# A change to a kernel

A Trainium2 kernel in raw Bass. Each change is traced through the code before it is run; then its result is given, and at the end why.

## The inputs

From the reference program:

~~~python
D_MODEL = 1024
BATCH = 1
SEQ = 512
DEPTH = 1
MLA_HEADS = 8
MLA_NOPE = 64
MLA_ROPE = 32
MLA_QK = MLA_NOPE + MLA_ROPE
MLA_V = 64
MLA_W = MLA_HEADS * MLA_V
MLA_Q_RANK = 256
MLA_KV_RANK = 128
ROPE_THETA = 10000.0
Q_BLOCK = 128
RWKV_HEADS = 8
RWKV_N = 64
RWKV_W = RWKV_HEADS * RWKV_N
DECAY_LORA = 64
AAA_LORA = 64
GATE_LORA = 128
MIX_W = MLA_W + RWKV_W
MLA_IN = MLA_Q_RANK + MLA_KV_RANK + MLA_ROPE
RWKV_IN = 3 * RWKV_W + DECAY_LORA + AAA_LORA + GATE_LORA
IN_W = MLA_IN + RWKV_IN
N_GROUPS = 4
EXPERTS_PER_GROUP = 8
N_EXPERTS = N_GROUPS * EXPERTS_PER_GROUP
TOP_K = 2
D_EXPERT = 256
NORM_EPS = 1e-6
LNX_EPS = 64e-5
DEPTH_2 = 2
DA_HEADS = 4
DA_QK_DIM = 64
DA_V_DIM = 2 * DA_QK_DIM
RET_HEADS = 4
RET_QK_DIM = 64
RET_V_DIM = 64
RET_CHUNK = 128
SC_WIDTH = 256
SC_GROUPS = 4
CONV_W = 3
D_FF = 2816
REL_BUCKETS = 32
REL_MAX_DIST = 128
EPS = 1e-6
N_BRANCH = 3
DA_QK_W = DA_HEADS * 2 * DA_QK_DIM
DA_V_W = DA_HEADS * DA_V_DIM
RET_QK_W = RET_HEADS * RET_QK_DIM
def setup_inputs(seed=0):
    out = dict(first_inputs(seed))
    for name, value in second_inputs(seed + 1).items():
        if name != "x":
            out[name + "_2"] = value
    return out
def setup_inputs(seed=0):
    import zlib
    import numpy as np
    out = dict(_drawn_inputs(seed))
    spreads = {}
    factors = {'g_cq': 2.941,
     'rw_w2': 2.778,
     'rw_k_k': 4.054,
     'rw_k_a': 4.206,
     'rw_lnx_g': 3.236,
     'rw_lnx_b': 3.528,
     'b_group': 4.934,
     'b_expert': 3.555,
     'b_gate_2': 8.0,
     'da_q_norm_g_2': 8.0,
     'da_k_norm_g_2': 8.0,
     'da_lambda_2': 3.966,
     'da_subln_g_2': 5.196,
     'ret_norm_g_2': 7.346,
     'sc_conv_b_2': 8.0,
     'ffn_conv_b_2': 8.0}
    for name, (base, spread) in spreads.items():
        noise = np.random.default_rng([zlib.crc32(name.encode()), seed]).standard_normal(out[name].shape)
        drawn = base * np.exp(spread * noise) if base else spread * noise
        out[name] = __import__('jax').numpy.asarray(drawn.astype(out[name].dtype))
    for name, factor in factors.items():
        out[name] = (out[name] * factor).astype(out[name].dtype)
    return out
~~~

## The kernel

This version passes the check below. Parts that the changes do not touch are left out, as marked.

~~~python
import itertools
from contextlib import ExitStack
import numpy as np
import concourse.bass as bass
from concourse import mybir
F32 = mybir.dt.float32
F32R = mybir.dt.float32r
I32 = mybir.dt.int32
ALU = mybir.AluOpType
ACT = mybir.ActivationFunctionType
AX = mybir.AxisListType
P = 128
T = 512
NT = T // P
# ... lines 15 to 18 left out
HM, NOPE, ROPE = 8, 64, 32
QK = NOPE + ROPE
QR, KVR = 256, 128
HR, RN = 8, 64
RW = HR * RN
# ... lines 24 to 26 left out
EXP_NEG_HALF = 0.6065306597126334
# ... lines 28 to 39 left out
R = 6
# ... lines 41 to 72 left out
SHIFT_ORDER = [0, 1, 2, 3, 4, 5, 12, 13, 6, 7, 8, 9, None, 10, None, 11]
AHEAD = 2
# ... lines 75 to 82 left out
def ends_pair(unit):
    return unit[0] % 2 == 1 and unit[1] == NT - 1
# ... lines 85 to 131 left out
def rwkv_order():
    pieces = iter(EARLY_PIECES)
    def early(segment):
        yield segment
        for _ in range(EARLY_AFTER.get(segment, 0)):
# ... lines 137 to 139 left out
    for c in range(3):
        scan = rwkv_scan(c)
        for segment in rwkv_prepare(c + 1):
            yield from early(segment)
            part = (segment[0], segment[2]) if segment[0] in ("cross", "grow") else segment[0]
            for _ in range(STEPS_BEHIND.count(part)):
                yield from early(next(scan))
            for _ in NORM_BEHIND.get(part, ()):
# ... lines 148 to 153 left out
ROWS_FIRST = ("rows", 0, 0)
LAST_EVEN_VALUES = NT * (HM - 1) + AHEAD + 1
def behind_rows():
    order = rwkv_order()
    assert next(order) == ROWS_FIRST
    return order
def rwkv_jobs(part, c, n):
    if part == "early":
        return [f"wq{c}"] if n == (WITH_LATENT.get(c, 4), 0) else []
    if part == "latent":
        return [f"wp{c}"] if n[0] == 0 else []
    blocks = [f"m{x}{c}_{hh}" for x in PRODUCTS for hh in range(2)]
    return {"rows": [f"ru{c}", f"ra{c}"], "decay": [f"rkk{c}"], "bonus": [f"rb{c}", f"rg{c}"], "late": [],
            "mix": [], "root": [], "factors": [], "hats": [], "masks": [], "others": [], "landed": [],
            "turned": [f"rt{c}_{x}" for x in "vbka"], "first": blocks[0:4], "second": blocks[4:],
            "keyed": [f"rwk{c}"], "cross": [f"ix{c}_{n}"], "grow": [f"iy{c}_{n}"] + ([f"iz{c}_{n}"] if n != 32 else []),
            "read": [f"rta{c}_{pp}" for pp in range(2)],
            "step": [f"cu{c}_{n}", f"cy{c}_{n}"] + ([f"cs{c}_{n}"] if n < NCH - 1 else []), "state": [],
            "mean": [f"gm{c}"], "spread": [f"gv{c}"], "output": []}[part]
def job_names():
    a = ["win0", "ssq1"]
    a += [f"win{m}" for m in range(1, 4)]
    a += ["cqss", "ckvss", "win4", "win5"]
    a += [f"vm{i}" for i in range(NT)] + ["krp"]
    for h in range(HM):
        begun = [[f"win{m}" for m, k in head_steps(h, half) if k == 0] for half in range(2)]
        a += [f"q{h}"] + ([f"k{h}"] if h % 2 == 0 else []) + begun[0] + [f"qss{h}", f"kss{h}"] + begun[1]
    units = [(h, i) for h in range(HM) for i in range(NT)]
    for n in range(len(units) + AHEAD + 1):
        if n < len(units):
# ... lines 184 to 196 stand in the diff
    a += ["wo0", "wo1", "route"] + [f"wo{m}" for m in range(2, 8)]
    a += ["tsum", "lt"] + [f"ht{i}_{x}" for i in range(NT - 1) for x in range(2)]
    a += ["pos"] + [f"ht{NT - 1}_{x}" for x in range(2)] + ["ssq2", "px0", "px1", "rw", "pxt0", "pxt1"]
    m = []
    for p in range(NPAIR):
# ... lines 202 to 204 left out
        m += ([f"bias{BIAS_BESIDE.index(p)}"] if p in BIAS_BESIDE else []) + [f"md{n}_{p}" for n in range(2)]
# ... lines 206 to 213 left out
    for n in range(len(dunits)):
        l += ["ds%d_%d_0" % dunits[n], "ds%d_%d_1" % dunits[n]] + ([HALVES[n // 2]] if n % 2 == 0 else [])
        if n >= AHEAD:
            l.append("dt%d_%d" % dunits[n - AHEAD])
        if n > AHEAD and dunits[n - AHEAD - 1][1] == NT - 1:
            l.append("do%d" % dunits[n - AHEAD - 1][0])
        l += AMID.get(n, [])
# ... lines 221 to 230 left out
def build(nc, ts_, out):
# ... lines 232 to 241 left out
    last_user = {"A": [f"win{m}" for m in range(18)] + [f"wo{m}" for m in range(8)],
# ... lines 243 to 262 left out
    A1, nA1 = offsets(P1_COLS)
    W1, nW1 = offsets(W1_COLS)
    A2, nA2 = offsets(P2_COLS)
    with ExitStack() as ctx:
# ... lines 267 to 282 left out
        with nc.sbuf_tensor("early", [P, nCE + nA1 + nW1], F32) as early:
# ... lines 284 to 287 left out
        p1 = early[:, nCE:nCE + nA1]
        w1 = early[:, nCE + nA1:nCE + nA1 + nW1]
        with nc.sbuf_tensor("arena", [P, ARENA], F32) as arena:
# ... lines 291 to 319 left out
        def cc(name, p=slice(0, P), n=None):
            for tile, table in ((matrices, CM), (cst, C), (early, CE)):
                if name in table:
                    o, w = table[name]
                    return tile[p, o:o + (n or w)]
        def par(t, tab, name, i=0, n=1, p=slice(0, P)):
            o, _ = tab[name]
            return t[p, o + i:o + i + n]
# ... lines 328 to 341 left out
            def filled(self, job):
                b, n = self.use(job)
                return FULL[JOB[job][0]][b], n + 1
            def taken(self, job):
                b, n = self.use(job)
                return FREE[JOB[job][0]][b], n + 1 + (JOB[job][0] == "F")
# ... lines 348 to 350 left out
            def nth(self, name, n=1):
                return ev(name), n + self.l * PER[name] if name in PER else n
# ... lines 353 to 357 left out
            def takes(self, job):
                ended.append((job, "free"))
                return FREE[JOB[job][0]][JOB[job][1] % BANKS[JOB[job][0]]]
            def tells(self, name):
                posts[name] = posts.get(name, 0) + 1
                return ev(name)
            def chained(self):
                self.n += 1
                return self.chain
# ... lines 367 to 370 left out
        def bank_of(job):
            return bank[JOB[job][1] % BANKS[JOB[job][0]]]
        V, S, G = nc.vector, nc.scalar, nc.gpsimd
        def tt(o, a, b, op):
            return V.tensor_tensor(o, a, b, op)
        def ts(o, a, s1, s2, op0, op1=None):
            return V.tensor_scalar(o, a, s1, s2, op0, op1) if op1 is not None else V.tensor_scalar(o, a, s1, None, op0)
        def stt(o, a, s, b, op0, op1):
            return V.scalar_tensor_tensor(out=o, in0=a, scalar=s, in1=b, op0=op0, op1=op1)
        def act_(o, i, f, bias=0.0, scale=1.0, accum=None):
            if f == ACT.Copy:
                return S.activation(o, i, f)
            kw = {} if accum is None else {"accum_out": accum}
            if isinstance(bias, float) and bias != 0.0:
                bias = small[0:o.shape[0], BIAS[bias]:BIAS[bias] + 1]
            return S.activation(o, i, f, bias=bias, scale=scale, **kw)
# ... lines 387 to 390 left out
        def log_exp_tables():
            tables(LOG_EXP_TABLES)
        def exp_tanh_tables():
            tables(EXP_TANH_TABLES)
        def log_of(sc, o, ps, eps, scale=1.0):
            act_(o, ps, ACT.Ln, eps, scale).then_inc(sc.chained(), 1)
# ... lines 397 to 403 left out
        RS_ = 516
        RAW = arena[:, 0:14 * RS_].rearrange("p (n w) -> p n w", n=14)
# ... lines 406 to 409 left out
        VT1, PT1, S1, TM = ch(o_, 4), ch(o_ + 2048, 4), ch(o_ + 4096, 2), ch(o_ + 5120, 6)
        SU = [S1[:, 0, :], S1[:, 1, :], COS[:, 0, :], SIN[:, 0, :]]
        OM = [Q1[:, 2 * p, :] for p in range(4)]
        KG, KROT = PT1[:, 1, :], PT1[64:96, 2, :]
        def unit_col(kind, n):
            at_ = 16 + 4 * ("max", "neg", "sum", "inv").index(kind) + n % 4
            return small[:, at_:at_ + 1]
        names = ["LW", "A", "KK", "KP", "B", "SQ", "RS", "L", "EL", "ENL", "ELX", "YS", "GL", "GS", "GR"]
        names += [f"{n}{q}" for q in range(2) for n in ("RT", "TKV", "TKB", "TKK", "TI", "MB", "MR", "KV", "RD", "BON", "G")]
        W = {n: arena[:, m0 + 512 * i:m0 + 512 * (i + 1)] for i, n in enumerate(names)}
# ... lines 420 to 423 left out
        W.update(YB=W["GS"], MT=W["LW"], TT=W["A"], TKA=W["KK"], KH=W["KK"], KT=W["KP"], BT=W["B"], XX=W["SQ"], MK=W["RS"],
# ... lines 425 to 433 left out
        units1 = [(h, i) for h in range(HM) for i in range(NT)]
        ident = cc("ident")
# ... lines 436 to 447 left out
        OUT_SQUARES = [TM[:, 2, :], TM[:, 3, :], TM[:, 4, :], TM[:, 0, :]]
        UQ_SPREAD = arena[:, 3200:3200 + 2 * HM * P].rearrange("p (n w) -> p n w", n=2 * HM)
# ... lines 450 to 454 left out
            pe.e.wait_ge(slot_full[s % R], 16 * loads_before(s))
            return (SPARE_OUT[m] if m in SPARE_OUT else ring[:, s % R, :]).rearrange("p (k n) -> p k n", k=TPS)
        def latent_half(pe, m, ks):
# ... lines 458 to 466 stand in the diff
            if ks[-1] == WITH_LATENT.get(m, 4) - 1:
                i.then_inc(pe.fills(f"wp{m}"), 1)
        def pe_A(pe):
            e = pe.e
            def project(m, ks=range(KD)):
                if m >= SPLIT_FROM:
                    return project_split(m, ks)
                if ks[0] == 0:
# ... lines 475 to 478 left out
                    if m >= 5:
                        pe.e.wait_ge(*pe.emptied(f"win{m}"))
                w = ring[:, m % R, :].rearrange("p (k n) -> p k n", k=TPS)
                ps = bank_of(f"win{m}")
# ... lines 483 to 489 left out
                if ks[-1] == KD - 1:
                    i.then_inc(pe.fills(f"win{m}"), 1)
            def project_split(m, ks):
                r = split_slot(m)
                wh, wl = (ring_low[:, r + x, :].rearrange("p (k n) -> p k n", k=TPS) for x in (1, 0))
                if ks[0] == 0:
                    pe.e.wait_ge(*pe.nth("in_split", splits_before(m)))
                    pe.e.wait_ge(*pe.emptied(f"win{m}"))
                ps = bank_of(f"win{m}")
# ... lines 499 to 502 left out
                if ks[-1] == KD - 1:
                    i.then_inc(pe.fills(f"win{m}"), 1)
# ... lines 505 to 507 left out
            mm(bank_of("ssq1")[:, :], cc("ones"), Q1[:, 0, :], start=True, stop=True).then_inc(pe.fills("ssq1"), 1)
# ... lines 509 to 511 left out
            for c in range(2):
                pe.e.wait_ge(*pe.nth("cqsq", c + 1))
                i = mm(ps[:, :], cc("ones"), TM[:, c, :], start=c == 0, stop=c == 1)
# ... lines 515 to 517 left out
            mm(ps[:, :], cc("ones"), TM[:, 2, :], start=True, stop=True).then_inc(pe.fills("ckvss"), 1)
# ... lines 519 to 529 left out
            mm(bank_of("krp")[0:QK, :], cc("perm96", slice(0, QK), QK), KG[0:QK, :], start=True, stop=True).then_inc(pe.fills("krp"), 1)
            pe.e.wait_ge(*pe.nth("in_split", 1))
            for h in range(HM):
# ... lines 533 to 537 left out
                if h % 2 == 0:
                    pe.e.wait_ge(*pe.emptied(f"k{h}"))
                    mm(bank_of(f"k{h}")[:, :], par(w1, W1, "uk", h * NOPE, 2 * NOPE), CQ[:, 2, :], start=True, stop=True).then_inc(pe.fills(f"k{h}"), 1)
                for m, k in head_steps(h, 0):
                    project_split(m, [k])
                for j, x in enumerate("qk"):
# ... lines 544 to 546 left out
                    mm(bank_of(f"{x}ss{h}")[:, :], cc("ones", slice(0, QK)), TM[0:QK, j, :], start=True, stop=True).then_inc(pe.fills(f"{x}ss{h}"), 1)
                for m, k in head_steps(h, 1):
                    project_split(m, [k])
            def scores(n):
                h, i_ = units1[n]
# ... lines 552 to 558 left out
            def turn(n):
                h, i_ = units1[n]
                pe.e.wait_ge(*pe.emptied(f"mt{h}_{i_}"))
                ps = bank_of(f"mt{h}_{i_}")
# ... lines 563 to 565 left out
                i.then_inc(pe.fills(f"mt{h}_{i_}"), 1)
            def mo(job, heads):
                if heads[0] % 2 == 0:
                    pe.e.wait_ge(*pe.emptied(job))
# ... lines 570 to 576 stand in the diff
                if heads[-1] % 2:
                    i.then_inc(pe.fills(job), 1)
            def output_sums(cs):
                if cs[0] == 0:
                    pe.e.wait_ge(*pe.emptied("moss"))
                for c in cs:
                    pe.e.wait_ge(*pe.nth("mosq", c + 1))
                    i = mm(bank_of("moss")[:, :], cc("ones"), OUT_SQUARES[c], start=c == 0, stop=c == 3)
                if cs[-1] == 3:
                    i.then_inc(pe.fills("moss"), 1)
            for n in range(len(units1) + AHEAD + 1):
                if n < len(units1):
# ... lines 589 to 604 stand in the diff
                rwkv_pe(pe, part, c, n)
            def route(k):
                pe.e.wait_ge(*pe.taken(f"wo{k}"))
                if k == 0:
                    pe.e.wait_ge(*pe.emptied("route"))
                    pe.e.wait_ge(*pe.nth("route_w", KD))
                i = mm(bank_of("route")[0:36, :], par(p1, A1, "w_route", k * 36, 36), X[:, k, :], start=k == 0, stop=k == KD - 1)
# ... lines 612 to 625 left out
            for i_ in range(NT):
                i = mm(bank_of("tsum")[:, i_:i_ + 1], R2[:, i_ * P:(i_ + 1) * P], cc("ones")[:, 0:1], start=True, stop=True)
# ... lines 628 to 630 left out
            for i_ in range(NT):
                i = mm(bank_of("lt")[:, i_ * 36:i_ * 36 + 36], CT[0:36, 0, i_ * P:(i_ + 1) * P], cc("ident", slice(0, 36), 36), start=True, stop=True)
# ... lines 633 to 657 left out
            mm(bank_of("ssq2")[:, :], cc("ones"), R2, start=True, stop=True).then_inc(pe.fills("ssq2"), 1)
# ... lines 659 to 680 left out
        PTs = [PT1, ch(m0, 4)]
        def rwkv_pe(pe, part, c, n):
            e, q = pe.e, c % 2
            if part == "rows":
                pe.e.wait_ge(*pe.emptied(f"ru{c}"))
# ... lines 686 to 689 left out
                mm(bank_of(f"ru{c}")[:, :], w2a2[0:64, cw], RAW[0:64, 12, 1:513], start=True, stop=True).then_inc(pe.fills(f"ru{c}"), 1)
                pe.e.wait_ge(*pe.emptied(f"ra{c}"))
                mm(bank_of(f"ra{c}")[:, :], w2a2[64:128, cw], RAW[64:128, 12, 1:513], start=True, stop=True).then_inc(pe.fills(f"ra{c}"), 1)
            elif part == "decay":
                pe.e.wait_ge(*pe.emptied(f"rkk{c}"))
                pe.e.wait_ge(*pe.nth("kksq", c + 1))
                mm(bank_of(f"rkk{c}")[:, :], cc("blk64"), W["SQ"], start=True, stop=True).then_inc(pe.fills(f"rkk{c}"), 1)
            elif part == "bonus":
                pe.e.wait_ge(*pe.emptied(f"rb{c}"))
                pe.e.wait_ge(*pe.nth("rkr", c + 1))
                mm(bank_of(f"rb{c}")[:, :], cc("blk64"), W["YB"], start=True, stop=True).then_inc(pe.fills(f"rb{c}"), 1)
# ... lines 701 to 703 left out
                mm(bank_of(f"rg{c}")[:, :], par(w1, W1, "g2", c * P, P), RAW[:, 13, 1:513], start=True, stop=True).then_inc(pe.fills(f"rg{c}"), 1)
# ... lines 705 to 816 left out
            elif part == "mean":
                pe.e.wait_ge(*pe.emptied(f"gm{c}"))
                pe.e.wait_ge(*pe.taken(f"cy{c}_{NCH - 1}"))
                mm(bank_of(f"gm{c}")[:, :], cc("blk64"), W["YS"], start=True, stop=True).then_inc(pe.fills(f"gm{c}"), 1)
            elif part == "spread":
                pe.e.wait_ge(*pe.emptied(f"gv{c}"))
                pe.e.wait_ge(*pe.nth("gnsq", c + 1))
                mm(bank_of(f"gv{c}")[:, :], cc("blk64"), W["GS"], start=True, stop=True).then_inc(pe.fills(f"gv{c}"), 1)
# ... lines 825 to 836 left out
        def act_A(sc):
# ... lines 838 to 848 left out
            inverse_root(TM[:, 5, :]).then_inc(sc.takes("ssq1"), 1)
            for m in range(3):
                sc.e.wait_ge(*sc.taken(f"win{m}"))
                act_(TM[:, m, :], CQ[:, m, :], ACT.Square).then_inc(sc.tells("cqsq"), 1)
# ... lines 853 to 855 left out
            log_exp_tables()
            def feature_out(m):
                sc.e.wait_ge(*sc.filled(f"win{m}"))
                ps = bank_of(f"win{m}")
                act_(RAW[:, m - 6, 1:513], ps[:, :], ACT.Copy).then_inc(sc.takes(f"win{m}"), 1)
            for j, (x, n, k) in enumerate((("cqss", QR, 3), ("ckvss", KVR, 4))):
                sc.e.wait_ge(*sc.filled(x))
                ps = bank_of(x)
                log_of(sc, TM[:, k, :], ps[:, :], EPS, 1.0 / n)
                sc.e.wait_ge(sc.chain, sc.n)
                inverse_root(TM[:, k, :]).then_inc(sc.takes(x), 1)
# ... lines 867 to 870 left out
            for h in range(HM):
# ... lines 872 to 876 left out
                for j, x in enumerate("qk"):
# ... lines 878 to 886 left out
                    act_(TM[0:w, j, :], (Q1 if x == "q" else K1)[0:w, h, :], ACT.Square).then_inc(sc.tells("qksq"), 1)
                for j, x in enumerate("qk"):
# ... lines 889 to 893 left out
                    log_of(sc, TM[0:w, 2 + j, :], ps[0:w, :], EPS, 1.0 / QK)
                    sc.e.wait_ge(sc.chain, sc.n)
                    inverse_root(TM[0:w, 2 + j, :]).then_inc(sc.takes(f"{x}ss{h}"), 1)
                for half in range(2):
                    for m, k in head_steps(h, half):
                        if k == KD - 1:
                            feature_out(m)
# ... lines 901 to 906 stand in the diff
                w = (i_ + 1) * P
                s = SU[n % 4][:, 0:w]
                act_(s, s, ACT.Exp, bias=unit_col("neg", n), accum=unit_col("sum", n)).then_inc(sc.tells("mexp"), 1)
                if n >= AHEAD:
# ... lines 911 to 934 stand in the diff
            sc.e.wait_ge(sc.chain, sc.n)
            inverse_root(TM[:, 4, :]).then_inc(sc.takes("moss"), 1)
            for part, c, n in behind_rows():
                rwkv_act(sc, part, c, n)
            def scaled(c):
                act_(H[:, c, :], X[:, c, :], ACT.Identity, scale=par(p1, A1, "g_ffn", c)).then_inc(sc.tells("h2"), 1)
# ... lines 941 to 966 left out
        def rows_out(sc, i_):
            for x in range(2):
                sc.e.wait_ge(*sc.filled(f"ht{i_}_{x}"))
                ps = bank_of(f"ht{i_}_{x}")
                act_(HT[:, i_, 512 * x:512 * x + 512], ps[:, :], ACT.Identity, scale=ROOT_T[:, i_:i_ + 1]).then_inc(sc.takes(f"ht{i_}_{x}"), 1)
        def mla_turned(sc, n):
            h, i_ = units1[n]
            sc.e.wait_ge(*sc.filled(f"mt{h}_{i_}"))
# ... lines 975 to 993 stand in the diff
                act_(W["SQ"], W["KK"], ACT.Square).then_inc(sc.tells("kksq"), 1)
            elif part == "decay":
                if c:
                    log_exp_tables()
                else:
                    sc.e.wait_ge(*sc.nth("mla_out", 4))
# ... lines 1000 to 1005 left out
                act_(W["ENL"], W["L"], ACT.Exp, scale=-1.0).then_inc(sc.chained(), 1)
# ... lines 1007 to 1050 left out
        def dve_A(dv):
# ... lines 1052 to 1054 left out
            for c in range(KD):
                if c % 2 == 0:
                    e.wait_ge(x_quarter[c // 2], 16 if c else 32)
                ts(K1[:, c, :], X[:, c, :], par(p1, A1, "g_mix", c), None, ALU.mult).then_inc(dv.tells("h1"), 1)
# ... lines 1059 to 1063 left out
            def latent_out(m):
                dv.e.wait_ge(*dv.filled(f"win{m}"))
                dv.e.wait_ge(*dv.taken("ssq1"))
                tt(CQ[:, m, :], bank_of(f"win{m}")[:, :], TM[:, 5, :], ALU.mult).then_inc(dv.takes(f"win{m}"), 1)
            latent_out(0)
            latent_out(1)
# ... lines 1070 to 1074 left out
            ts(ang, ang, cc("inv_freq"), None, ALU.mult).then_inc(dv.chained(), 1); dv.e.wait_ge(dv.chain, dv.n)
            MAGIC, C1, C2 = 12582912.0, 6.28125, 0.0019353071795864769
            for quarter, o in ((0.25, COS), (0.0, SIN)):
                o = o[:, 0, :]
                ts(kf, ang, 0.15915494309189535, quarter, ALU.mult, ALU.add).then_inc(dv.chained(), 1); dv.e.wait_ge(dv.chain, dv.n)
                ts(kf, kf, MAGIC, None, ALU.add).then_inc(dv.chained(), 1); dv.e.wait_ge(dv.chain, dv.n)
                ts(kf, kf, -MAGIC, None, ALU.add).then_inc(dv.chained(), 1); dv.e.wait_ge(dv.chain, dv.n)
                stt(r, kf, -C1, ang, ALU.mult, ALU.add).then_inc(dv.chained(), 1); dv.e.wait_ge(dv.chain, dv.n)
                stt(r, kf, -C2, r, ALU.mult, ALU.add).then_inc(dv.chained(), 1); dv.e.wait_ge(dv.chain, dv.n)
# ... lines 1084 to 1092 stand in the diff
            V.memset(KG[0:64, :], 0.0).then_inc(dv.chained(), 1); dv.e.wait_ge(dv.chain, dv.n)
            ts(KG[64:96, :], KR[64:96, 0, :], par(p1, A1, "g_kn", p=slice(64, 96)), None, ALU.mult).then_inc(dv.tells("kev"), 1)
            for x, ks, t, g in (("cqss", (0, 1), 3, "g_cq"), ("ckvss", (2,), 4, "g_ckv")):
                dv.e.wait_ge(*dv.taken(x))
                for k in ks:
                    stt(CQ[:, k, :], CQ[:, k, :], par(p1, A1, g, k if k < 2 else 0), TM[:, t, :], ALU.mult, ALU.mult).then_inc(dv.tells("cqn"), 1)
            tt(TM[64:96, 1, :], KR[64:96, 0, :], KR[64:96, 0, :], ALU.mult).then_inc(dv.tells("kev"), 1)
            for m in (4, 5):
                dv.e.wait_ge(*dv.filled(f"win{m}"))
                tt(RAW[:, m + 8, 1:513], bank_of(f"win{m}")[:, :], TM[:, 5, :], ALU.mult).then_inc(dv.takes(f"win{m}"), 1)
# ... lines 1103 to 1112 left out
            for h in range(HM):
# ... lines 1114 to 1116 left out
                stt(q, q, GAIN_Q, TM[:, 2, :], ALU.mult, ALU.mult).then_inc(dv.tells("qkn"), 1)
                dv.e.wait_ge(*dv.taken(f"kss{h}"))
                stt(K1[0:NOPE, h, :], K1[0:NOPE, h, :], par(p1, A1, "g_kn", p=slice(0, NOPE)), TM[0:NOPE, 3, :], ALU.mult, ALU.mult).then_inc(dv.tells("qkn"), 1)
                tt(K1[NOPE:QK, h, :], KROT, TM[64:96, 3, :], ALU.mult).then_inc(dv.tells("qkn"), 1)
                if h < HM - 1:
                    q_out(h + 1)
                dv.e.wait_ge(*dv.nth("qkn", 3 * h + 1))
                tt(TM[NOPE:QK, 4, :], swapped, SIN[QK:P, 0, :], ALU.mult).then_inc(dv.chained(), 1)
                tt(rope, rope, COS[NOPE:QK, 0, :], ALU.mult).then_inc(dv.chained(), 1); dv.e.wait_ge(dv.chain, dv.n)
# ... lines 1126 to 1131 stand in the diff
                mla_scores_dve(dv, n)
                if n in range(8, 8 + KD):
                    w = par(p1, A1, "w_route", (n - 8) * 36, 36)
                    ts(w, w, par(p1, A1, "g_ffn", n - 8), None, ALU.mult).then_inc(dv.tells("route_w"), 1)
                if n == 16:
                    ts(small[:, 8:12], par(p1, A1, "w0", 0, 4), 0.5, None, ALU.mult).then_inc(dv.tells("columns"), 1)
                    ts(small[:, 12:16], par(p1, A1, "a0", 0, 4), 0.5, None, ALU.mult).then_inc(dv.tells("columns"), 1)
# ... lines 1139 to 1152 stand in the diff
            for c in range(4):
                stt(H[:, c, :], OM[c], par(p1, A1, "g_mla_out", c), TM[:, 4, :], ALU.mult, ALU.mult).then_inc(dv.tells("mla_out"), 1)
            dv.e.wait_ge(dv.chain, dv.n)
            dv.e.wait_ge(*dv.nth("mla_out", 4))
# ... lines 1157 to 1173 left out
        def mla_scores_dve(dv, n):
            h, i_ = units1[n]
# ... lines 1176 to 1178 left out
            if n >= 4:
                dv.e.wait_ge(*dv.filled("mt%d_%d" % units1[n - 4]))
            V.tensor_tensor_reduce(SU[n % 4][:, 0:w], ps[:, 0:w], cc("causal")[:, 512 - w:512], QK ** -0.5, 3 * NEG,
                                           ALU.add, ALU.max, unit_col("max", n)).then_inc(dv.takes(f"ms{h}_{i_}"), 1)
            dv.e.wait_ge(*dv.taken(f"ms{h}_{i_}"))
            ts(unit_col("neg", n), unit_col("max", n), -1.0, None, ALU.mult).then_inc(dv.tells("mmax"), 1)
        def mla_prob_dve(dv, n):
            h, i_ = units1[n]
# ... lines 1187 to 1189 left out
            V.reciprocal(r, unit_col("sum", n)).then_inc(dv.chained(), 1); dv.e.wait_ge(dv.chain, dv.n)
            ts(SU[n % 4][:, 0:w], SU[n % 4][:, 0:w], r, None, ALU.mult).then_inc(dv.tells("mprob"), 1)
            if i_ == 2 and h % 2 == 0 and h:
                p = h // 2 - 1
# ... lines 1194 to 1209 stand in the diff
                return
            if part == "landed":
                return add_latent_half(dv, c)
            q, w = c % 2, W
            r_, k_, v_ = (RAW[:, j + c, 1:513] for j in (0, 4, 8))
            one = lambda name: par(p1, A1, name, c)
            c64 = lambda a: a.rearrange("p (n w) -> p n w", w=64)
            over = lambda name, k: cc(name).unsqueeze(1).to_broadcast([P, k, 64])
            if part == "rows":
                if c:
                    dv.e.wait_ge(*dv.filled(f"rta{c - 1}_1"))
# ... lines 1221 to 1226 stand in the diff
            elif part == "mix":
                dv.e.wait_ge(*dv.taken(f"ra{c}"))
                ts(w["A"], w["A"], 0.5, 0.5, ALU.mult, ALU.add).then_inc(dv.chained(), 1); dv.e.wait_ge(dv.chain, dv.n)
                ts(w["B"], w["A"], -1.0, one("k_a"), ALU.add, ALU.mult).then_inc(dv.chained(), 1); dv.e.wait_ge(dv.chain, dv.n)
# ... lines 1231 to 1363 left out
        def router(dv):
# ... lines 1365 to 1430 left out
            for i_ in range(NT):
                ts(FIRST_PLACED[:, i_, :], cc("row_names"), RT("float_row")[:, i_:i_ + 1], None, ALU.is_equal).then_inc(dv.chained(), 1)
# ... lines 1433 to 1448 left out
            V.tensor_copy(ROW_INDEX, cc("row_index")).then_inc(dv.chained(), 1)
# ... lines 1450 to 1536 left out
        def act_M(sc):
# ... lines 1538 to 1541 left out
            for p in range(NPAIR):
# ... lines 1543 to 1545 left out
                act_(TGM, gate_up(p)[0], ACT.Tanh, scale=0.5).then_inc(sc.tells("m_tanh"), 1)
# ... lines 1547 to 1576 left out
        def dve_M(dv):
# ... lines 1578 to 1580 left out
            for p in range(NPAIR):
# ... lines 1582 to 1598 left out
                ts(placed, ROW_OF[0], row, None, ALU.is_equal).then_inc(dv.chained(), 1); dv.e.wait_ge(dv.chain, dv.n)
# ... lines 1600 to 1620 left out
        def split_input_weights(po, m):
            r = split_slot(m)
            po.e.wait_ge(win_full[m % SPLIT_SETS], 16 * (m // SPLIT_SETS - 1))
            po.e.wait_ge(*po.filled(f"win{m - 3 if m >= SPLIT_FROM + 3 else r + 1}"))
# ... lines 1625 to 1651 left out
        def pool_L(po):
            po.sec = "L"
            def split_low(s):
                slot = (slot0["L"] + s) % R
# ... lines 1656 to 1712 left out
        def act_F(sc):
            with sc.e.Fori(0, NE) as l:
                sc.l = l
                for k in range(2):
                    sc.e.wait_ge(*sc.filled(f"fg{k}"))
                    ps = bank_of(f"fg{k}")
                    act_(TGF[:, k, :], ps[:, :], ACT.Tanh, scale=0.5).then_inc(sc.tells("f_tanh"), 1)
# ... lines 1720 to 1807 left out
        def bias_rows(dv):
            dv.e.wait_ge(ev("rel_in"), 32)
            dv.e.wait_ge(ev("comb_stored"), 16)
            for h in range(DH):
                ts(REPB[0:32, h * P:(h + 1) * P], cc("ones", slice(0, 32)), RELB[0:32, h:h + 1], None, ALU.mult).then_inc(dv.tells("rel_rep"), 1)
# ... lines 1813 to 1820 left out
        def pe_L(pe):
            pe.sec = "L"
            e = pe.e
            for l in range(L2):
                pe.l = l
                slot = iter(range(n_slots["L"]))
# ... lines 1827 to 1831 left out
                def row_sums():
                    pe.e.wait_ge(*pe.nth("Lsum", 1))
                    pe.e.wait_ge(*pe.emptied("ssq3"))
                    mm(bank_of("ssq3")[:, :], cc("ones"), ACC, start=True, stop=True).then_inc(pe.fills("ssq3"), 1)
# ... lines 1836 to 1889 left out
                for h in range(DH):
                    for j, x in enumerate("qk"):
# ... lines 1892 to 1894 left out
                        mm(ps[:, :], cc("blk64"), SQH[2 * h + j], start=True, stop=True).then_inc(pe.fills(f"d{x}ss{h}"), 1)
                def turned_halves(x, c):
# ... lines 1897 to 1900 left out
                    mm(ps[:, :], cc("perm64"), src[:, c, :], start=True, stop=True).then_inc(pe.fills(f"{x}p{c}"), 1)
# ... lines 1902 to 1963 left out
                def attention_sum(h):
                    pe.e.wait_ge(*pe.emptied(f"doss{h}"))
                    pe.e.wait_ge(*pe.nth("Losq", h + 1))
                    mm(bank_of(f"doss{h}")[:, :], cc("ones"), ODA_ROOT[h], start=True, stop=True).then_inc(pe.fills(f"doss{h}"), 1)
# ... lines 1968 to 1979 left out
                for c in range(2):
# ... lines 1981 to 1983 left out
                    mm(ps[:, :], cc("blk64"), ORET_ROOT[c], start=True, stop=True).then_inc(pe.fills(f"ross{c}"), 1)
# ... lines 1985 to 2001 left out
                for k in range(KF):
                    chunk(f"ffg{k}", first=k == 0)
                    if k == 0:
                        pe.e.wait_ge(*pe.emptied("ssq4"))
                        pe.e.wait_ge(*pe.nth("Lsum", 2))
                        mm(bank_of("ssq4")[:, :], cc("ones"), SQL[:, 0, :], start=True, stop=True).then_inc(pe.fills("ssq4"), 1)
# ... lines 2008 to 2025 left out
        def act_L(sc):
# ... lines 2027 to 2032 left out
            for c in range(KD):
                e.wait_ge(*sc.taken(f"cb{c}_{NPAIR - 1}"))
                act_(H_high[:, c, :], X[:, c, :], ACT.Identity, scale=G_NEXT[:, c:c + 1]).then_inc(ev("Lhh"), 1)
# ... lines 2036 to 2043 left out
            for l in range(L2):
# ... lines 2045 to 2076 left out
                for i_ in range(NT):
                    sc.e.wait_ge(*sc.filled(f"dav{i_}"))
                    ps = bank_of(f"dav{i_}")
                    act_(DAV[:, i_, :], ps[:, :], ACT.Identity, scale=ROOT_T[:, i_:i_ + 1]).then_inc(sc.takes(f"dav{i_}"), 1)
                split_high(2)
                for i_ in range(NT):
                    sc.e.wait_ge(*sc.filled(f"rv{i_}"))
                    ps = bank_of(f"rv{i_}")
                    act_(RVt[:, i_, :], ps[:, 0:256], ACT.Identity, scale=ROOT_T[:, i_:i_ + 1]).then_inc(sc.takes(f"rv{i_}"), 1)
# ... lines 2086 to 2101 left out
                def half_done(job):
# ... lines 2103 to 2107 left out
                    if job[0:3] == "scb":
                        sc.e.wait_ge(*sc.nth("Lscaled", c + 1))
                        act_(TL[:, 1 + c, :], RG[:, c, :], ACT.Tanh, scale=0.5).then_inc(sc.tells("Lrgt"), 1)
# ... lines 2111 to 2147 left out
                def gate_tanh(b, m):
# ... lines 2149 to 2152 left out
                    act_(t, t, ACT.Tanh, bias=q2("b_gate", b * 8 + m), scale=0.5).then_inc(sc.tells("Lgt"), 1)
# ... lines 2154 to 2164 left out
                for c in range(KD):
# ... lines 2166 to 2168 left out
                    act_(H_high[:, c, :], X[:, c, :], ACT.Identity, scale=q2("g_ffn", c)).then_inc(sc.tells("Lhh"), 1)
                    act_(SQL[:, c, :], X[:, c, :], ACT.Square).then_inc(sc.tells("Lsq"), 1)
                split_high(1)
                for k in range(KF):
# ... lines 2173 to 2181 left out
                    act_(TF[:, k % 2, :], GP[:, k % 2, 2:514], ACT.Identity, bias=q2("fcb", k), scale=q2("fcw", 2 * KF + k)).then_inc(sc.tells("Lfc"), 1)
                    split_high(1)
                    sc.e.wait_ge(*sc.nth("Lconv", k + 1))
                    act_(TF[:, 2 + k % 2, :], TF[:, k % 2, :], ACT.Tanh, scale=0.5).then_inc(sc.tells("Lft"), 1)
                if l == L2 - 1:
                    split_high(KF - 2)
                else:
                    split = 2
                    e.wait_ge(ev("g_next"), 32 + l * 16)
                    for m in range(8):
# ... lines 2192 to 2195 left out
                        act_(H_high[:, m, :], X[:, m, :], ACT.Identity, scale=G_NEXT[:, m:m + 1]).then_inc(sc.tells("Lhh"), 1)
# ... lines 2197 to 2209 left out
        def dve_L(dv):
# ... lines 2211 to 2232 left out
            for l in range(L2):
# ... lines 2234 to 2242 left out
                ts(small[:, 26:27], q2("gq"), DQ ** -0.5, None, ALU.mult).then_inc(dv.chained(), 1)
                ts(small[:, 27:28], q2("retg"), 0.5, None, ALU.mult).then_inc(dv.chained(), 1)
                tt(small[:, 28:29], q2("subln"), q2("one_minus"), ALU.mult).then_inc(dv.chained(), 1)
                ts(q2("b_gate", 0, 24), q2("b_gate", 0, 24), 0.5, None, ALU.mult).then_inc(dv.tells("Lbgate"), 1)
# ... lines 2247 to 2266 left out
                def middle(job):
                    c = int(job[-1])
                    if job[2] == "p":
# ... lines 2270 to 2272 left out
                        tt(t, bank_of(job)[:, :], cc("ret_sin"), ALU.mult).then_inc(dv.takes(job), 1)
# ... lines 2274 to 2303 left out
                for n, (h, i_) in enumerate(dunits):
# ... lines 2305 to 2307 left out
                    for m in range(2):
# ... lines 2309 to 2319 left out
                        ts(row_cols("neg", n, m), row_cols("max", n, m), -1.0, None, ALU.mult).then_inc(dv.tells("Lmax"), 1)
# ... lines 2321 to 2326 left out
                    if n >= 2 and n % 2 == 0 and VECTOR_SLOTS[0] + n // 2 - 1 in VECTOR_SLOTS:
                        s = VECTOR_SLOTS[0] + n // 2 - 1
                        slot = (slot0["L"] + s) % R
# ... lines 2330 to 2665 left out
def kernel(**a):
# ... lines 2667 to 2687 left out
    win = np.concatenate([w[:, 0:QR + KVR], kr, feat[:, 3 * RW:3 * RW + P], feat[:, 3 * RW + P:], feat[:, 0:3 * RW]], 1)
# ... lines 2689 to 2695 left out
        dq, dk, dv, rq, rk, rv, rg, sb_, sc_, sx, gt = (w[:, o[i]:o[i + 1]] for i in range(11))
# ... lines 2697 to 2718 left out
    p1 = {"g_mix": cols(a["g_mix"][0]), "g_cq": cols(a["g_cq"][0]), "g_ckv": cols(a["g_ckv"][0]),
# ... lines 2720 to 2737 left out
        p2.append(np.concatenate([d[n] for n, _ in P2_COLS], 1))
# ... lines 2739 to 2754 left out
~~~

## The check

Each version is built for the chip and then run in the instruction-level simulator with its race detector on. The run must end, and the outputs must be finite and agree with the reference within bounds. A version can fail by a data race, a semaphore race, a deadlock, NaN or inf, wrong values, a read of memory that it has not written, or a refusal by the build. The simulator fills memory that was never written with NaN and refuses most reads of bytes that still belong to an earlier tile.

## Change 1, to the kernel above

~~~diff
--- before.py
+++ after.py
@@ -184,13 +184,13 @@
             a.append("ms%d_%d" % units[n])
         if n in WIN_BESIDE_UNITS and WIN_BESIDE_UNITS[n][1][0] == 0:
             a.append(f"win{WIN_BESIDE_UNITS[n][0]}")
+        if n == LAST_EVEN_VALUES:
+            a += rwkv_jobs(*ROWS_FIRST) + [f"mo{HM // 2 - 1}"]
         if 0 <= n - AHEAD < len(units):
             a.append("mt%d_%d" % units[n - AHEAD])
-        if n == LAST_EVEN_VALUES:
-            a.append(f"mo{HM // 2 - 1}")
-        elif n == len(units) + AHEAD:
-            a += ["moss"] + rwkv_jobs(*ROWS_FIRST)
-        elif n > AHEAD and ends_pair(units[n - AHEAD - 1]):
+        if n == len(units) + AHEAD:
+            a.append("moss")
+        elif n != LAST_EVEN_VALUES and n > AHEAD and ends_pair(units[n - AHEAD - 1]):
             a.append(f"mo{units[n - AHEAD - 1][0] // 2}")
     for segment in behind_rows():
         a += rwkv_jobs(*segment)
@@ -458,9 +458,9 @@
             w = out_weights(pe, m)
             if ks[0] == 0:
                 pe.e.wait_ge(*pe.emptied(f"wp{m}"))
-                if m == 0:
-                    pe.e.wait_ge(*pe.nth("mla_out", 4))
             for k in ks:
+                if m == 0 and k < 4:
+                    pe.e.wait_ge(*pe.nth("mla_out", k + 1))
                 if k >= 4:
                     pe.e.wait_ge(*pe.nth("rw_out", k - 3))
                 i = mm(bank_of(f"wp{m}")[:, :], w[:, k, :], H[:, k, :], start=k == 0, stop=k == WITH_LATENT.get(m, 4) - 1)
@@ -570,7 +570,7 @@
                 ps = bank_of(job)
                 for hh in heads:
                     pe.e.wait_ge(*pe.taken(f"mt{hh}_{NT - 1}"))
-                    pt = PTs[hh % 2]
+                    pt = PTs[(hh + 1) % 2]
                     for j in range(NT):
                         i = mm(ps[64 * (hh % 2):64 * (hh % 2) + 64, j * P:T], VT1[:, j, hh * 64:hh * 64 + 64],
                                pt[:, j, j * P:T], start=j == 0, stop=j == NT - 1)
@@ -589,16 +589,16 @@
                     scores(n)
                 if n in WIN_BESIDE_UNITS:
                     project(*WIN_BESIDE_UNITS[n])
+                if n == LAST_EVEN_VALUES:
+                    rwkv_pe(pe, *ROWS_FIRST)
+                    mo(f"mo{HM // 2 - 1}", (HM - 2,))
                 if 0 <= n - AHEAD < len(units1):
                     turn(n - AHEAD)
-                if n == LAST_EVEN_VALUES:
-                    mo(f"mo{HM // 2 - 1}", (HM - 2,))
-                elif n == len(units1) + AHEAD:
-                    output_sums(range(0, 3))
-                    rwkv_pe(pe, *ROWS_FIRST)
+                if n == len(units1) + AHEAD:
+                    output_sums(range(0, 1))
                     mo(f"mo{HM // 2 - 1}", (HM - 1,))
-                    output_sums(range(3, 4))
-                elif n > AHEAD and ends_pair(units1[n - AHEAD - 1]):
+                    output_sums(range(1, 4))
+                elif n != LAST_EVEN_VALUES and n > AHEAD and ends_pair(units1[n - AHEAD - 1]):
                     h = units1[n - AHEAD - 1][0]
                     mo(f"mo{h // 2}", (h - 1, h))
             for part, c, n in behind_rows():
@@ -901,6 +901,15 @@
             def output_square(c):
                 sc.e.wait_ge(*sc.taken(f"mo{c}"))
                 act_(OUT_SQUARES[c], OM[c], ACT.Square).then_inc(sc.tells("mosq"), 1)
+            def weighted(slot):
+                if SHIFT_ORDER[slot] is None:
+                    return
+                c, done = SHIFT_ORDER[slot], slot - SHIFT_ORDER[:slot].count(None)
+                if c >= 12:
+                    sc.e.wait_ge(*sc.taken(f"win{c - 8}"))
+                if done > 1:
+                    sc.e.wait_ge(*sc.nth("shifted", done - 1))
+                act_(TM[:, c % 2, :], RAW[:, c, 0:512], ACT.Identity, scale=par(p1, A1, "mu", c)).then_inc(sc.tells("weighted"), 1)
             exp_tanh_tables()
             for n, (h, i_) in enumerate(units1):
                 sc.e.wait_ge(*sc.nth("mmax", n + 1))
@@ -911,24 +920,19 @@
                     mla_turned(sc, n - AHEAD)
                 if n in WIN_BESIDE_UNITS and WIN_BESIDE_UNITS[n][1][-1] == KD - 1:
                     feature_out(WIN_BESIDE_UNITS[n][0])
-                if n % 2 == 0 and SHIFT_ORDER[n // 2] is not None:
-                    c, done = SHIFT_ORDER[n // 2], n // 2 - SHIFT_ORDER[:n // 2].count(None)
-                    if c >= 12:
-                        sc.e.wait_ge(*sc.taken(f"win{c - 8}"))
-                    if done > 1:
-                        sc.e.wait_ge(*sc.nth("shifted", done - 1))
-                    act_(TM[:, c % 2, :], RAW[:, c, 0:512], ACT.Identity, scale=par(p1, A1, "mu", c)).then_inc(sc.tells("weighted"), 1)
+                if n % 2 == 0 and n < len(units1) - 2:
+                    weighted(n // 2)
                 if n in GATE_TANH:
                     c, scale = GATE_TANH[n]
                     rows = slice(0, 64) if c == 12 else slice(0, P)
                     sc.e.wait_ge(*sc.nth("shifted", SHIFT_ORDER.index(13) + 1))
                     act_(RAW[rows, c, 1:513], RAW[rows, c, 1:513], ACT.Tanh, scale=scale).then_inc(sc.tells("wa_in"), 1)
-                if n >= len(units1) - 3:
-                    output_square(n - len(units1) + 3)
+                if n in (15, 23, 29):
+                    output_square((15, 23, 29).index(n))
             for n in range(len(units1) - AHEAD, len(units1)):
                 mla_turned(sc, n)
+            weighted(len(units1) // 2 - 1)
             rwkv_act(sc, *ROWS_FIRST)
-            log_exp_tables()
             sc.e.wait_ge(*sc.filled("moss"))
             ps = bank_of("moss")
             log_of(sc, TM[:, 4, :], ps[:, :], EPS, 1.0 / 512)
@@ -975,19 +979,20 @@
             ps = bank_of(f"mt{h}_{i_}")
             if i_ == 0 and h >= 2:
                 sc.e.wait_ge(*sc.filled(f"mo{(h - 2) // 2}"))
-            o = PTs[h % 2][:, 0:i_ + 1, i_ * P:(i_ + 1) * P]
+            o = PTs[(h + 1) % 2][:, 0:i_ + 1, i_ * P:(i_ + 1) * P]
             act_(o, ps[:, 0:(i_ + 1) * P].rearrange("p (n w) -> p n w", n=i_ + 1), ACT.Copy).then_inc(sc.takes(f"mt{h}_{i_}"), 1)
         def rwkv_act(sc, part, c, n):
             q = c % 2
             if part == "rows":
                 if c == 0:
-                    sc.e.wait_ge(*sc.filled(f"mo{HM // 2 - 1}"))
+                    sc.e.wait_ge(*sc.filled(f"mt{HM - 1}_{NT - 1}"))
                     sc.e.wait_ge(*sc.nth("columns", 5))
                 sc.e.wait_ge(*sc.filled(f"ru{c}"))
                 act_(W["LW"], bank_of(f"ru{c}")[:, :], ACT.Tanh, bias=small[:, 8 + c:9 + c], scale=0.5).then_inc(sc.takes(f"ru{c}"), 1)
                 sc.e.wait_ge(*sc.filled(f"ra{c}"))
                 act_(W["A"], bank_of(f"ra{c}")[:, :], ACT.Tanh, bias=small[:, 12 + c:13 + c], scale=0.5).then_inc(sc.takes(f"ra{c}"), 1)
                 if c == 0:
+                    log_exp_tables()
                     sc.e.wait_ge(*sc.taken("mo3"))
                     act_(OUT_SQUARES[3], OM[3], ACT.Square).then_inc(sc.tells("mosq"), 1)
                 sc.e.wait_ge(*sc.nth("kk0", c + 1))
@@ -1084,9 +1089,9 @@
                 if quarter:
                     ts(r, r, 1.5707963267948966, None, ALU.add).then_inc(dv.chained(), 1); dv.e.wait_ge(dv.chain, dv.n)
                 ts(o, r, 3.1415925, -3.1415925, ALU.min, ALU.max).then_inc(dv.tells("angles"), 1)
+            latent_out(2)
             for c in range(KD):
                 tt(H[:, c, :], K1[:, c, :], TM[:, 5, :], ALU.mult).then_inc(dv.tells("h1"), 1)
-            latent_out(2)
             dv.e.wait_ge(*dv.filled("win3"))
             tt(KR[64:96, 0, :], bank_of("win3")[64:96, :], TM[64:96, 5, :], ALU.mult).then_inc(dv.takes("win3"), 1)
             dv.e.wait_ge(*dv.taken("win3"))
@@ -1126,6 +1131,13 @@
                 tt(rope, rope, TM[NOPE:QK, 4, :], ALU.add).then_inc(dv.tells("qkrot"), 1)
             V.memset(RAW[:, :, 0:1], 0.0).then_inc(dv.chained(), 1)
             ts(cc("filling")[:, 0:14], par(p1, A1, "mu", 0, 14), -1.0, 1.0, ALU.mult, ALU.add).then_inc(dv.chained(), 1); dv.e.wait_ge(dv.chain, dv.n)
+            def shifted(slot):
+                if SHIFT_ORDER[slot] is None:
+                    return
+                c = SHIFT_ORDER[slot]
+                dv.e.wait_ge(*dv.taken(f"win{ {12: 4, 13: 5}.get(c, c + 6)}"))
+                dv.e.wait_ge(*dv.nth("weighted", SHIFT_ORDER[:slot + 1].index(c) + 1 - SHIFT_ORDER[:slot].count(None)))
+                stt(RAW[:, c, 1:513], RAW[:, c, 1:513], cc("filling")[:, c:c + 1], TM[:, c % 2, :], ALU.mult, ALU.add).then_inc(dv.tells("shifted"), 1)
             for n in range(len(units1)):
                 if n >= AHEAD:
                     mla_prob_dve(dv, n - AHEAD)
@@ -1139,14 +1151,15 @@
                 if n == 26:
                     dv.e.wait_ge(*dv.nth("wa_in", 2))
                     ts(RAW[:, 13, 1:513], RAW[:, 13, 1:513], 0.5, 0.5, ALU.mult, ALU.add).then_inc(dv.tells("gl_in"), 1)
-                if n % 2 and SHIFT_ORDER[n // 2] is not None:
-                    c = SHIFT_ORDER[n // 2]
-                    dv.e.wait_ge(*dv.taken(f"win{ {12: 4, 13: 5}.get(c, c + 6)}"))
-                    dv.e.wait_ge(*dv.nth("weighted", SHIFT_ORDER[:n // 2 + 1].index(c) + 1 - SHIFT_ORDER[:n // 2].count(None)))
-                    stt(RAW[:, c, 1:513], RAW[:, c, 1:513], cc("filling")[:, c:c + 1], TM[:, c % 2, :], ALU.mult, ALU.add).then_inc(dv.tells("shifted"), 1)
+                if n % 2 and n < len(units1) - 1:
+                    shifted(n // 2)
             for n in range(len(units1) - AHEAD, len(units1)):
                 mla_prob_dve(dv, n)
             rwkv_dve(dv, *ROWS_FIRST)
+            shifted(len(units1) // 2 - 1)
+            decay_parts(dv, 0)
+            dv.e.wait_ge(*dv.filled("mo3"))
+            V.tensor_copy(OM[3], bank_of("mo3")[:, :]).then_inc(dv.takes("mo3"), 1)
             decay_sums(dv, 0)
             dv.e.wait_ge(*dv.taken("mo3"))
             dv.e.wait_ge(*dv.taken("moss"))
@@ -1194,16 +1207,14 @@
                 dv.e.wait_ge(*dv.filled(f"mo{p}"))
                 ps = bank_of(f"mo{p}")
                 V.tensor_copy(OM[p], ps[:, :]).then_inc(dv.takes(f"mo{p}"), 1)
-            if n == len(units1) - 1:
-                dv.e.wait_ge(*dv.filled("mo3"))
-                ps = bank_of("mo3")
-                V.tensor_copy(OM[3], ps[:, :]).then_inc(dv.takes("mo3"), 1)
         def add_latent_half(dv, m):
             dv.e.wait_ge(*dv.filled(f"wp{m}"))
             tt(X[:, m, :], X[:, m, :], bank_of(f"wp{m}")[:, :], ALU.add).then_inc(dv.takes(f"wp{m}"), 1)
+        def decay_parts(dv, c):
+            dv.e.wait_ge(*dv.taken(f"ru{c}"))
+            ts(W["LW"], W["LW"], -0.5 * EXP_NEG_HALF, -0.5 * EXP_NEG_HALF, ALU.mult, ALU.add).then_inc(dv.chained(), 1)
         def decay_sums(dv, c):
-            dv.e.wait_ge(*dv.taken(f"ru{c}"))
-            ts(W["LW"], W["LW"], -0.5 * EXP_NEG_HALF, -0.5 * EXP_NEG_HALF, ALU.mult, ALU.add).then_inc(dv.chained(), 1); dv.e.wait_ge(dv.chain, dv.n)
+            dv.e.wait_ge(dv.chain, dv.n)
             V.tensor_tensor_scan(W["L"], cc("scan_keep"), W["LW"], 0.0, ALU.mult, ALU.add).then_inc(dv.tells("scan"), 1)
         def rwkv_dve(dv, part, c, n):
             if part in ("early", "latent"):
@@ -1221,6 +1232,7 @@
                 ts(w["KK"], k_, one("k_k"), None, ALU.mult).then_inc(dv.tells("kk0"), 1)
             elif part == "decay":
                 if c:
+                    decay_parts(dv, c)
                     decay_sums(dv, c)
                 dv.e.wait_ge(*dv.nth("scan", 2 * c + 1))
                 tt(w["ELX"], w["L"], w["LW"], ALU.subtract).then_inc(dv.tells("scan"), 1)
~~~

### Trace

1. The hunks in order.
- `job_names`: at n == LAST_EVEN_VALUES, the jobs `ru0`, `ra0`, `mo3` now come before `mt`; `moss` stays at n == 34.
- `latent_half`: `wp0` waits for `mla_out` k+1 per chunk.
- `mo`: `pt` becomes `PTs[(hh + 1) % 2]`.
- `pe_A` loop: rows and the first half of `mo3` come before `turn`; `output_sums` splits into 0 and 1..3.
- `act_A`: `weighted(slot)` is a helper, its last slot moves after the turned copies; output squares move to n = 15, 23, 29; the table load moves.
- `mla_turned`: writes `PTs[(h + 1) % 2]`. `rwkv_act` rows waits for `mt7_3`, not `mo3`.
- `dve_A`: `latent_out(2)` comes before the `H` writes; `shifted(slot)` is a helper with its last slot after rows; the `mo3` evacuation moves after rows; `decay_parts` is split from `decay_sums`.

2. Numbers. LAST_EVEN_VALUES = 4*7+2+1 = 31, `len(units1)` = 32, and the loop runs n = 0..34. At n = 31 the names are `ms7_3`, a possible win, `ru0`, `ra0`, `mo3`, `mt7_1`. PE issues scores(31), project, rows, mo(6), turn(29): the same order. At n = 34: `moss`, and PE runs output_sums(0), mo(7), output_sums(1..3). `mo3` is named once. `ends_pair` gives n = 10, 18, 26 for `mo0..mo2`, unchanged. The order agrees.

3. Can the early rows deadlock? ACT frees `ru0` only after `filled("mt7_3")`, and PE fills that at n = 33. `mt7_1`, `mt7_2`, `mt7_3` must get banks while `ru0` and `ra0` are held. The `BANKS` table and the job kinds are in lines left out, so bank reuse cannot be settled. Apart from banks: turn(31) needs `mprob` 32, which DVE posts before rows. DVE then goes to shifted(15), which needs the last `weighted`. ACT issues that after `mla_turned(31)`, needing `shifted` 13, posted before. No cycle in the printed waits.

4. `latent_half`: for m = 0 the waits are `mla_out` 1, 2, 3, 4 for k = 0..3, and DVE tells `mla_out` per `H[:, c, :]` in that order. Each chunk read follows its write. Closed.

5. `latent_out(2)` earlier: it waits `filled("win2")` and `taken("ssq1")`, and reads TM[:,5]. The `H` writes need only K1 and TM[:,5]. PE's early projections feed on K1, so `win2` does not visibly need `H`. No cycle is seen.

6. Output squares. `mo0` is copied by DVE in mla_prob_dve(10), iteration 12; `mo1` in prob 18, iteration 20; `mo2` in prob 26, iteration 28. ACT waits `taken` at n = 15, 23, 29, and each is met by an earlier DVE iteration. They land in TM 2, 3, 4, while the shift traffic uses TM[:, c % 2], that is 0 and 1. `OUT_SQUARES[3]` is TM[:,0]. The last user of TM0 is c = 10, slot 13; DVE reads it in its iteration 27, well before it takes `mo3`, and ACT waits `taken("mo3")`. The last slot is c = 11, in TM1, so it does not touch TM0. Closed.

7. `weighted(15)`: done = 15-2 = 13, so it waits `shifted` 13. DVE `shifted(15)` waits `weighted` 16-2 = 14. Slots 12 and 14 are None and return. Counts agree.

8. DVE tail: `decay_parts` waits `taken("ru0")`, then the `mo3` copy follows with `filled("mo3")`, then `decay_sums` waits the chain. PE fills `mo3` after `mt7_3` is taken by ACT, which precedes rows on ACT. The LW read-after-write holds through `dv.chain`.

9. PT buffers. `PTs = [PT1, ch(m0, 4)]`. Head 7 now uses PT1, and head 6 uses `ch(m0, 4)`. W starts at m0 with LW, A, KK, KP of 512 words each, so chunk j = 2 of `PTs[1]` is W["KK"]. Head 6's first half of `mo3` reads `pt[:, 2, 256:512]` on PE at n = 31. Who overwrites this region next?
- ACT writes LW and A after `sc.filled("mt7_3")`. PE issues turn(31) at n = 33, after mo(6), and the Trainium skill's TensorE page says matmuls start and complete in program order. So that wait covers mo(6). Closed for ACT.
- DVE writes `ts(w["KK"], k_, one("k_k"), ...)` in rows. What orders it after mo(6)?

10. For c = 0, the rows branch has only `if c: dv.e.wait_ge(*dv.filled(f"rta{c - 1}_1"))` ahead of the KK write, so there is no wait. Formerly mla_prob_dve(31) ended with `dv.e.wait_ge(*dv.filled("mo3"))`, which covered both halves. That block is removed; its replacement stands after rows, `shifted` and `decay_parts`, hence after the KK write.

11. Could an earlier wait cover it indirectly? The last printed DVE waits on PE are in mla_scores_dve(31): the scores `ms7_3`, and `filled` of units1[27] = `mt6_3`. PE fills `ms7_3` by scores(31) at n = 31, before rows and mo(6). `mt6_3` is turned at n = 29. mla_prob_dve(31) consumes ACT's exp(31). ACT issues that exp before `mla_turned(29)`; its newest preceding PE wait is `mt7_0`, turned at PE n = 30. Also before mo(6). The output squares at ACT n = 29 depend on `mo2`, finished by PE at n = 26. Lines 1187 to 1189 are left out; `r` and `w` must be set up there, and the exp result consumed. Nothing printed gives them a wait on `mo3`. `shifted(15)` and `taken("ru0")` come after the write.

12. Is the overlap real in time? PE must run rows' matmuls and then mo(6), while DVE needs exp(31), a reciprocal and a scale before KK. PE may usually be ahead, yet no semaphore forces it: mo(6) sits behind rows, which has waits of its own. The engines are independent and synchronise only through semaphores, as the Trainium skill's overview page says. If DVE wins, head 6's probabilities in chunk 2 are replaced by finite KK values.

13. The same region at the start: head 0 now writes at m0 from unit 0 instead of head 1 from unit 4. Early users of m0 are in lines left out, so this stays unsettled. KG and KROT lie in PT1, which is now first written later, by head 1, so that side is only relaxed.

14. Weighing: the bank question of step 3 cannot be settled. The unordered pair of steps 9 to 11, PE reading `PTs[1]` chunk 2 for head 6 and DVE writing W["KK"] for c = 0, follows from printed lines and exists on every schedule as a missing order. A race detector is forecast to report it before any value is compared.

Verdict before the run: it fails with a data race (chance of passing: 17 in 100).

### Result

The version failed with a data race.

~~~text
RaceCondition: Single-core race (core 0)
WRITE(arena) without proper synchronization with prior op READ(arena) which is PE instruction #513, but this WRITE is only synchronized with PE instructions through #508.
Prior Instruction I-1632 :  PE Matmult out=[dt.float32@bank0_set+256:[[512, 64], [1, 256]]] in=[dt.float32@arena_set+8512:[[28164, 128], [1, 256]], dt.float32@arena_set+19904:[[28164, 128], [1, 64]]] start_tensor_calc=False stop_tensor_calc=False tile_size=(128, 64) tile_position=(0, 0) 
Current Instruction I-17027 : DVE TensorScalarPtr out=[dt.float32@arena_set+8256:[[28164, 128], [1, 512]]] in=[dt.float32@arena_set+2065:[[28164, 128], [1, 512]], dt.float32@early_set+2208:[[6144, 128], [1, 1]]] op0=AluOpType.mult reverse0=False op1=AluOpType.bypass reverse1=False apply_transpose=False is_tensor_scalar_addr=False is_scalar_tensor_tensor=False is_tensor_tensor_scan=False negate_second_output=False  update:S[kk0]++1
~~~

## Trying a fix

Steps 9 to 11 found it: DVE's I-17027 writes `W["KK"]` at arena+8256 for 512 words; PE's #513 reads head 6's chunk 2 at 8512. DVE is synchronized only through #508. `mt7_1`, filled after mo(6), supplies the order without awaiting `mo3`.

~~~diff
--- before.py
+++ after.py
@@ -1230,4 +1230,6 @@
                 if c:
                     dv.e.wait_ge(*dv.filled(f"rta{c - 1}_1"))
+                else:
+                    dv.e.wait_ge(*dv.filled(f"mt{HM - 1}_1"))
                 ts(w["KK"], k_, one("k_k"), None, ALU.mult).then_inc(dv.tells("kk0"), 1)
             elif part == "decay":
~~~

PE issues turn(29) after mo(6), so the fill of `mt7_1` orders all of head 6's reads before the KK write. turn(29) needs `mprob` 30, which DVE has posted, so the wait closes no cycle in printed lines. Head 7's reads of `VT1` are followed by the `mo3` wait before later DVE parts. Bank reuse and later writers in left-out lines remain the risk, and the first race may hide another; passing is likelier than not. Chance of passing: 77 in 100.

The patched version passed the check.

The run confirms that ordering DVE's KK write after the `mt7_1` fill removes the race and uncovers no second fault; the patched version was not run on a chip. The patch cures the fault, giving up the overlap of that write with mo(6) and turn(29). The forecast's "turn(29) needs `mprob` 30" guesses at waits of `turn` in left-out lines.

## Why change 1 failed

The deciding rule comes from the Trainium skill's overview: engines are ordered only by semaphores. Before the change, the `filled("mo3")` wait at the end of `mla_prob_dve(31)` protected this write. The result on a chip could be wrong: if DVE gets there first, the matmul takes KK values as probabilities. That timing was not run.

The trace in hindsight. The forecast was right, for the real cause. Steps 9 to 11 decided it: the aliased chunk, the missing wait, and the search for an indirect order. Steps 3 and 7 misread one count: `weighted(15)` has done = 13 and waits `nth("shifted", done - 1)`, that is `shifted` 12, not 13. DVE posts 13 before `shifted(15)`, so the conclusion that this wait makes no cycle stands. Step 3's bank doubt and step 13's doubt about early users of `m0` rested on left-out lines; the patched version, with both unchanged, passed, which settles them for the simulator only. Step 3's "turn(31) needs `mprob` 32" is likewise a guess at left-out lines of `turn`. Step 11 calls the wait for `ms7_3` printed, but in `mla_scores_dve` no such wait is printed; it would stand in lines 1176 to 1178, which are left out. Step 12's remark that PE may usually be ahead is a guess that no run tests.

To carry over. When an evacuation with its wait is moved later on a queue, check each write it used to precede against the buffers still being read by the matmuls that wait covered, aliases included. Where such a write overlaps one of those buffers and no other wait orders it after the reads, a wait must stand before it.
